# Transformer layer: retention, stick-breaking attention, memory attention, convolutional feed-forward

A Trainium2 kernel in Tile, and a series of changes to it. Each change is traced through the code, then its result is given.

`trunk` unrolls one transformer layer with Python loops; nearly all matmul operands outside retention are split into a high and a low F32R part, and two or three matmuls per block accumulate in a PSUM bank. Retention tiles run as a software pipeline (`part`, `post`, `turn`, `scores`, `mix`, `store`) that `weave`, up to step `NEND`, interleaves with the stick-breaking steps; both write their results to the DRAM tiles `mix_s` and `mixs_s`. `out_proj` loads these, applies `WO`, the residual and the layer norm, and transposes each row tile into `X1`; memory attention then fills `o_s` and `os_s`, and a second `out_proj` fills `X2` for the feed-forward part. Pools hand out slots by tag, and waits between engines are derived from the tile accesses in the order in which the code writes them.

## The inputs

The reference program's inputs, by name, type and shape:

~~~text
x_prompt: float32 [1, 1024, 1024]
x_sample: float32 [1, 32, 1024]
cache_sb_k: float32 [1, 1, 8, 512, 64]
cache_sb_v: float32 [1, 1, 8, 512, 64]
state_ret: float32 [1, 1, 4, 128, 128]
state_ffn_conv: float32 [1, 1, 2, 5632]
cache_mem_k: float32 [1, 1, 4, 256, 256]
cache_mem_v: float32 [1, 1, 4, 256, 256]
mem_prompt: float32 [1, 256, 1024]
w_in: float32 [1, 1024, 3584]
w_o: float32 [1, 1024, 1024]
ln1_g: float32 [1, 1024]
ln1_b: float32 [1, 1024]
w_q_mem: float32 [1, 1024, 1024]
w_k_mem: float32 [1, 1024, 1024]
w_v_mem: float32 [1, 1024, 1024]
w_o_mem: float32 [1, 1024, 1024]
ln2_g: float32 [1, 1024]
ln2_b: float32 [1, 1024]
w_up: float32 [1, 1024, 5632]
conv_w: float32 [1, 3, 5632]
conv_b: float32 [1, 5632]
w_down: float32 [1, 2816, 1024]
ln3_g: float32 [1, 1024]
ln3_b: float32 [1, 1024]
~~~

## The kernel

This version passes the check below. Parts that the changes do not touch are left out, as marked.

~~~python
import math
from contextlib import ExitStack
import numpy as np
import concourse.bass as bass
import concourse.tile as tile
from concourse import mybir
from concourse._compat import with_exitstack
F32 = mybir.dt.float32
F32R = mybir.dt.float32r
AF = mybir.ActivationFunctionType
ALU = mybir.AluOpType
PSUM = bass.MemoryType.PSUM
D = 1024
KT = 8
NP = 1024
NS = 32
NT = NP + NS
NCH = 3
CWS = (384, 384, 288)
CO = (0, 384, 768)
RH = 4
SBH = 8
SDH = 64
PAST = 512
NMEM = 256
MH = 4
MDH = 256
DFF = 2816
NF = DFF // 128
LN_EPS = 1e-5
RMS_EPS = 1e-6
ALPHA = 2.0 ** 0.25
C_COS, C_SIN, C_QD, C_KD, C_MASK, C_INV, C_VAL, C_ID = 0, 576, 1152, 1156, 1160, 1288, 1320, 1352
C_W = 1480
GAMMA = [1.0 - 2.0 ** (-5.0 - h) for h in range(RH)]
# ... lines 36 to 57 left out
def trunk(ctx: ExitStack, tc: tile.TileContext, I, O):
    nc = tc.nc
    ET = ctx.enter_context
    dma = nc.sync.dma_start
    dma_out = nc.sync.dma_start
    def pool(name, space=None, side=None):
        kw = {"space": space} if space is not None else {}
        if side:
            kw["side"] = side
        return tc.tile_pool(name=name, bufs=1, reuse_waits="tile", **kw)
    dr = ET(tc.tile_pool(name="dr", bufs=1, space=bass.MemoryType.DRAM))
    qT_s = dr.tile([512, NT], F32, name="qT_s")
    mix_s = dr.tile([8, 128, KT, 128], F32, name="mix_s")
    mixs_s = dr.tile([128, KT, NS], F32, name="mixs_s")
    o_s = dr.tile([8, 128, KT, 128], F32, name="o_s")
    os_s = dr.tile([128, KT, NS], F32, name="os_s")
    x1_s = dr.tile([NT, D], F32, name="x1_s")
    x2_s = dr.tile([NT, D], F32, name="x2_s")
    cpool = ET(tc.tile_pool(name="cpool", bufs=1))
    wp = ET(tc.tile_pool(name="wp", bufs=9))
    rawp = ET(tc.tile_pool(name="rawp", bufs=4))
    xa = ET(tc.tile_pool(name="xa", bufs=1))
    ident = cpool.tile([128, 128], F32, name="ident")
    mhalf = cpool.tile([128, 1], F32, name="mhalf")
    nc.gpsimd.memset(mhalf, -0.5)
    def raw_tile(shape, name):
        return rawp.tile(shape, F32, name=name, tag="raw")
    def split(raw, hi, lo):
        nc.scalar.copy(hi, raw)
        nc.vector.tensor_tensor(out=lo, in0=raw, in1=hi.bitcast(F32), op=ALU.subtract)
    def load_w(src, shape, name):
        raw = raw_tile(shape, "r" + name)
        dma(out=raw, in_=src)
        hi = wp.tile(shape, F32R, name=name + "h", tag="w")
        lo = wp.tile(shape, F32R, name=name + "l", tag="w")
        split(raw, hi, lo)
        return hi, lo
    def rsqrt(out, var, eps):
        nc.gpsimd.tensor_scalar(out=out, in0=var, scalar1=eps, scalar2=None, op0=ALU.add)
        nc.gpsimd.tensor_tensor(out=out, in0=out, in1=mhalf[:out.shape[0]], op=ALU.pow)
    def mm(out, lhsT, rhs, start, stop):
        nc.tensor.matmul(out, lhsT, rhs, start=start, stop=stop)
    def activations(name):
        return [xa.tile([128, KT, 2, w], F32R, name=f"{name}{c}", tag=f"xc{c}") for c, w in enumerate(CWS)]
    def weave(main, side):
        tm, ts = sum(c for c, _ in main), sum(c for c, _ in side)
        side, dm, ds = list(side), 0.0, 0.0
        for c, f in main:
            f()
            dm += c
            while side and ds + 0.5 * side[0][0] <= dm / tm * ts:
                ds += side[0][0]
                side.pop(0)[1]()
        for _, f in side:
            f()
    PARTS = ((0, 3), (3, 6), (6, 8))
    def feat_chunk(acc, wh, wl, X, ks=(0, KT)):
        for k in range(*ks):
            xh, xl = X(k)
            mm(acc, wh[:, k], xh, k == 0, False)
            mm(acc, wh[:, k], xl, False, False)
            mm(acc, wl[:, k], xh, False, k == KT - 1)
    def chunk_of(XC, c):
        return lambda k: (XC[c][:, k, 0], XC[c][:, k, 1])
    def fold_sample(out, acc):
        nc.scalar.copy(out, acc[32:64, :out.shape[1]])
        nc.vector.tensor_tensor(out=out, in0=acc[0:32, :out.shape[1]], in1=out, op=ALU.add)
    ps = ET(tc.tile_pool(name="ps", bufs=2, space=PSUM))
    turns = [0]
    def bank(tag, name, shape=(128, 512)):
        return ps.tile(list(shape), F32, name=name, tag=tag)
    def acc_tile():
        turns[0] += 1
        return bank("pa" if turns[0] % 2 else "pb", "acc")
    RP = ExitStack()
    rp_ = RP.enter_context(pool("rp", side="right"))
    SBP = ExitStack()
    sb = SBP.enter_context(pool("sb"))
    def acc1():
        return bank("pa", "acc1")
    def tr_tile():
        return bank("pc", "tr")
    XC = activations("x")
    def load_x(c, js=range(4)):
        for j in js:
            raw = sb.tile([128, 2, CWS[c]], F32, name=f"rx{c}_{j}", tag="fb"[j % 2], bufs=2)
            dma(out=raw, in_=I[f"xT{c}"][:, 2 * j:2 * j + 2])
            split(raw, XC[c][:, 2 * j:2 * j + 2, 0], XC[c][:, 2 * j:2 * j + 2, 1])
    def qk_chunk(m, w, c):
        st = {}
        def part(p):
            if p == 0:
                st["acc"] = acc1()
            acc = st["acc"]
            feat_chunk(acc[:, :CWS[c]], w[m][0], w[m][1], chunk_of(XC, c), PARTS[p])
            if p == 2:
                ev = rp_.tile([128, 512], F32, name="ev", tag="ev", bufs=2)
                nc.scalar.copy(ev[:, :CWS[c]], acc[:, :CWS[c]])
                dst = qT_s if m < 4 else O["kT"]
                dma_out(out=dst[128 * (m % 4):128 * (m % 4) + 128, CO[c]:CO[c] + CWS[c]], in_=ev[:, :CWS[c]])
        return [(len(range(*PARTS[p])) * 3 * CWS[c] * 0.00042, lambda p=p: part(p)) for p in range(3)]
    first = {}
    raw = raw_tile([128, KT, 128], "rwqk0")
    first[0] = tuple(wp.tile([128, KT, 128], F32R, name="wqk0" + x, tag="w") for x in "hl")
# ... lines 162 to 175 left out
    cst = rp_.tile([128, C_ID], F32, name="cst")
    dma(out=cst, in_=I["consts"][:, 0:C_ID])
    dma(out=ident, in_=I["consts"][:, C_ID:C_ID + 128])
    xs = rp_.tile([128, KT, 64], F32R, name="xs")
# ... lines 180 to 192 left out
    for t in range(9):
# ... lines 194 to 196 left out
        ev = rp_.tile([128, 512], F32, name="ev", tag="ev", bufs=2)
# ... lines 198 to 202 left out
    def retention_weights(h):
        return [load_w(I["wret"][h, u], [128, 2, 512], f"wr{h}_{u}") for u in range(4)]
    RW, RS = {}, {}
    def retention_tile(h, t):
        n = 128 if t < 8 else NS
        st = {}
        def load():
            if t == 8:
                RW[h] = retention_weights(h)
                RS[h, 8] = rp_.tile([128, 128], F32, name="S0", tag="S0", bufs=1)
                dma(out=RS[h, 8], in_=I["state_ret"][h])
        def part(p):
            if p == 0:
                st["acc"] = acc1()
            token_tile(st["acc"], RW[h], t, PARTS[p])
        def post():
            if t < 8:
                src = st["acc"]
            else:
                src = rp_.tile([128, 512], F32, name="ev", tag="ev", bufs=2)
# ... lines 223 to 225 left out
            ra = rp_.tile([128, 2, 2, 64], F32, name="ra", tag="ra", bufs=2)
            rb = rp_.tile([128, 2, 2, 64], F32, name="rb", tag="rb", bufs=1)
            for i, cc in ((0, C_QD), (1, C_KD)):
                v_in = src[:n, 128 * i:128 * i + 128].rearrange("p (a b) -> p a b", a=2)
                sc = cst[:n, cc + h:cc + h + 1]
                nc.vector.scalar_tensor_tensor(out=ra[:n, i], in0=v_in, scalar=sc, in1=cosb,
                                               op0=ALU.mult, op1=ALU.mult)
                nc.vector.scalar_tensor_tensor(out=rb[:n, i], in0=v_in, scalar=sc, in1=sinb,
                                               op0=ALU.mult, op1=ALU.mult)
            sg = rp_.tile([128, 128], F32, name="sg", tag="sg", bufs=3)
            nc.scalar.activation(sg[:n], src[:n, 384:512], AF.Sigmoid)
            vr = rp_.tile([128, 128], F32, name="vr", tag="vr", bufs=2)
            nc.scalar.copy(vr[:n], src[:n, 256:384])
            nc.vector.scalar_tensor_tensor(out=sg[:n], in0=src[:n, 384:512], scalar=math.sqrt(128.0), in1=sg[:n],
                                           op0=ALU.mult, op1=ALU.mult)
            nc.gpsimd.tensor_tensor(out=ra[:n, :, 0], in0=ra[:n, :, 0], in1=rb[:n, :, 1], op=ALU.subtract)
            nc.gpsimd.tensor_tensor(out=ra[:n, :, 1], in0=ra[:n, :, 1], in1=rb[:n, :, 0], op=ALU.add)
            st.update(vr=vr, sg=sg, q=ra[:n, 0].rearrange("p a b -> p (a b)"), k=ra[:n, 1].rearrange("p a b -> p (a b)"))
        def turn():
            tr = tr_tile()
            nc.tensor.transpose(tr[:, 0:n], st["q"], ident[:n, :n])
            nc.tensor.transpose(tr[:, 128:128 + n], st["k"], ident[:n, :n])
            qk = rp_.tile([128, 2, 128], F32, name="qk", tag="qk", bufs=2)
            nc.scalar.copy(qk[:, :, :n], tr[:, 0:256].rearrange("p (a b) -> p a b", a=2)[:, :, :n])
            st.update(qT=qk[:, 0, :n], kT=qk[:, 1, :n])
        def scores():
            rp = bank("pd", "rps")
            mm(rp[:n, 0:n], st["kT"], st["qT"], True, True)
            sm = rp_.tile([128, 128], F32, name="sm", tag="sm", bufs=1)
            nc.vector.tensor_tensor(out=sm[:n, :n], in0=rp[:n, 0:n], in1=cst[:n, C_MASK:C_MASK + n], op=ALU.mult)
            st.update(rp=rp, sm=sm)
        def mix():
            S = RS.get((h, t))
            rp, sm, vr, sg = st["rp"], st["sm"], st["vr"], st["sg"]
            mm(rp[:n, 128:256], sm[:n, :n], vr[:n], True, S is None)
            if S is not None:
                mm(rp[:n, 128:256], st["qT"], S, False, True)
            mm(rp[:, 256:384], st["k"], vr[:n], True, True)
            ss = rp_.tile([128, 1], F32, name="ss", tag="ss", bufs=2)
            nc.scalar.activation(vr[:n], rp[:n, 128:256], AF.Square, accum_out=ss[:n])
            nc.vector.tensor_tensor(out=sg[:n], in0=rp[:n, 128:256], in1=sg[:n], op=ALU.mult)
            cdec = GAMMA[h] ** n
            S_new = rp_.tile([128, 128], F32, name="S", tag="S", bufs=2)
            if S is None:
                nc.vector.tensor_scalar(out=S_new, in0=rp[:, 256:384], scalar1=cdec, scalar2=None, op0=ALU.mult)
            else:
                nc.gpsimd.tensor_scalar(out=S, in0=S, scalar1=cdec, scalar2=None, op0=ALU.mult)
                nc.vector.scalar_tensor_tensor(out=S_new, in0=rp[:, 256:384], scalar=cdec, in1=S,
                                               op0=ALU.mult, op1=ALU.add)
            RS[h, t + 1] = S_new
            if t >= 7:
                dma_out(out=O["st_p" if t == 7 else "st_s"][h], in_=S_new)
            rsqrt(ss[:n], ss[:n], 128.0 * RMS_EPS)
            nc.scalar.activation(sg[:n], sg[:n], AF.Copy, scale=ss[:n])
        def store():
            tr2 = tr_tile()
            nc.tensor.transpose(tr2[:, 0:n], st["sg"][:n], ident[:n, :n])
            ro = rp_.tile([128, 128], F32, name="ro", tag="ro", bufs=2)
            nc.scalar.copy(ro[:, :n], tr2[:, 0:n])
            dma_out(out=mix_s[t, :, h] if t < 8 else mixs_s[:, h], in_=ro[:, :n])
        return dict(load=load, part=part, post=post, turn=turn, scores=scores, mix=mix, store=store, n=n)
    def retention_steps(tiles):
        T = [retention_tile(h, t) for h, t in tiles]
        N = len(T)
        out = []
        get = lambda i: T[i] if 0 <= i < N else None
        for i in range(N + 3):
            cur, one, two, three = get(i), get(i - 1), get(i - 2), get(i - 3)
            def step(p, cur=cur, one=one, two=two, three=three):
                if p == 0:
                    if three:
                        three["store"]()
                    if cur:
                        cur["load"]()
                        cur["part"](0)
                    if two:
                        two["mix"]()
                elif p == 1:
                    if cur:
                        cur["part"](1)
                    if one:
                        one["turn"]()
                else:
                    if cur:
                        cur["part"](2)
                        cur["post"]()
                    if one:
                        one["scores"]()
            for p in range(3):
                out.append((2.0 if cur else 0.4, lambda p=p, step=step: step(p)))
        return out
    def z_tile():
        return bank("pb", "z")
    def pv_tile():
        return bank("pd", "pv")
    def fold_o(pv, e, w):
        ot = sb.tile([128, 256], F32, name="ot", tag="ot", bufs=2)
        sl = slice(64 * e, 64 * e + 64)
        nc.scalar.copy(ot[sl, :w], pv[64:128, :w])
        nc.vector.tensor_tensor(out=ot[sl, :w], in0=pv[0:64, :w], in1=ot[sl, :w], op=ALU.add)
        return ot[sl, :w]
    def dup_load(raw, src):
        dma(out=raw[0:64], in_=src)
        dma(out=raw[64:128], in_=src)
    def stick_head(hd):
        m, e = hd // 2, hd % 2
        rows = slice(64 * hd, 64 * hd + 64)
        H, F, AT = {}, {}, {}
        def prepare():
# ... lines 335 to 337 left out
            dup_load(kr, O["kT"][rows, 0:NP])
            vr = raw_tile([128, 8, 64], f"vr{hd}")
            dma(out=vr, in_=O["v"][0:NP, rows].rearrange("(t p) d -> p t d", p=128))
            q = sb.tile([128, NP], F32R, name="sq_", tag="sbq", bufs=2)
            nc.scalar.copy(q, qr)
            nc.vector.tensor_tensor(out=q[64:128], in0=qr[64:128], in1=q[64:128].bitcast(F32), op=ALU.subtract)
            kh = sb.tile([128, 1088], F32R, name="kh", tag="kst", bufs=3)
            kl = sb.tile([128, 1088], F32R, name="kl", tag="kst", bufs=3)
            split(kr, kh[:, :NP], kl[:, :NP])
            v = sb.tile([128, 10, 128], F32R, name="v", tag="sbv", bufs=2)
            split(vr, v[:, 0:8, 0:64], v[:, 0:8, 64:128])
            H.update(q=q, kh=kh, kl=kl, v=v)
        def score(i):
# ... lines 351 to 354 left out
            f = sb.tile([128, NP], F32, name="f", tag="f", bufs=2)
            b = sb.tile([128, NP], F32, name="b", tag="b", bufs=2)
# ... lines 357 to 373 left out
        def turn(i, g):
            half = i % 2
            if half == 0 and g == 0:
                for gg in range((i + 5) // 4):
                    AT[gg] = tuple(sb.tile([128, 4, 256], F32R, name=x, tag="at", bufs=4) for x in ("ath", "atl"))
# ... lines 379 to 388 left out
            split(src, ah[:, 0:j1 - j0, dsl], al[:, 0:j1 - j0, dsl])
        def value(i):
            pv = pv_tile()
            for j in range(i + 1):
                ah, al = AT[j // 4]
                mm(pv[:, :256], H["v"][:, j], ah[:, j % 4], j == 0, False)
                mm(pv[:, :256], H["v"][:, j], al[:, j % 4], False, j == i)
            o = fold_o(pv, e, 256)
            dma_out(out=mix_s[i - 1:i + 1, 64 * e:64 * e + 64, 4 + m].rearrange("t p c -> p t c"),
                    in_=o.rearrange("p (t c) -> p t c", t=2))
        blocks = []
        for i in range(8):
            tv = [(0.7 * min(4, i + 1 - 4 * g), lambda i=i, g=g: turn(i, g)) for g in range((i + 4) // 4)]
            if i % 2:
                tv.append((0.25 * (i + 1), lambda i=i: value(i)))
            blocks.append(((0.6 * (i + 1), lambda i=i: score(i)), tv))
        return (2.0, prepare), blocks
    NK = PAST + NS
    def stick_sample(m):
        H = {}
        def prepare():
# ... lines 410 to 414 left out
            qr = sb.tile([128, 2, NS], F32, name="qrs", tag="qrs", bufs=1)
            for half in range(2):
                dma(out=qr[64 * half:64 * half + 64], in_=qT_s[128 * m:128 * m + 128, NP:NT].rearrange("(e d) t -> d e t", e=2))
            vr = raw_tile([128, 5, 2, 64], f"cvr{m}")
            dma(out=vr[:, 0:4].rearrange("p t e d -> p t (e d)"), in_=I["cv"][m])
            dma(out=vr[:NS, 4].rearrange("p e d -> p (e d)"), in_=O["v"][NP:NT, 128 * m:128 * m + 128])
            kh = sb.tile([128, 2, NK], F32R, name="kh", tag="kst", bufs=3)
            kl = sb.tile([128, 2, NK], F32R, name="kl", tag="kst", bufs=3)
            split(kr, kh, kl)
            v = sb.tile([128, 5, 2, 128], F32R, name="v", tag="sbv", bufs=2)
            split(vr[:, 0:4], v[:, 0:4, :, 0:64], v[:, 0:4, :, 64:128])
            split(vr[:NS, 4], v[:NS, 4, :, 0:64], v[:NS, 4, :, 64:128])
            q = sb.tile([128, 2, 64], F32R, name="qs", tag="qs", bufs=1)
            nc.gpsimd.memset(q.bitcast(F32), 0.0)
# ... lines 429 to 433 left out
        def score():
            q, kh, kl = H["q"], H["kh"], H["kl"]
            f = sb.tile([128, NP], F32, name="f", tag="f", bufs=2)
            b = sb.tile([128, NP], F32, name="b", tag="b", bufs=2)
# ... lines 438 to 450 left out
        def turn():
            b = H["b"]
            tr = tr_tile()
            ah = sb.tile([128, 5, 64], F32R, name="ath", tag="at", bufs=4)
            al = sb.tile([128, 5, 64], F32R, name="atl", tag="at", bufs=4)
# ... lines 456 to 461 left out
        def value():
# ... lines 463 to 469 left out
            o = sb.tile([NS, 2, 64], F32, name="os", tag="os", bufs=1)
# ... lines 471 to 475 left out
        def store():
            tr = tr_tile()
            nc.tensor.transpose(tr[:, :NS], H["o"].rearrange("p e d -> p (e d)"), ident[:NS, :NS])
            ot = sb.tile([128, 256], F32, name="ot", tag="ot", bufs=2)
            nc.scalar.copy(ot[:, :NS], tr[:, :NS])
            dma_out(out=mixs_s[:, 4 + m], in_=ot[:, :NS])
        return (2.0, prepare), [((2.5, score), [(1.5, turn), (1.5, value), (0.3, store)])]
    def stick_steps():
        jobs = []
        for m in range(4):
            jobs += [stick_head(2 * m), stick_head(2 * m + 1), stick_sample(m)]
        out = [jobs[0][0]]
        turns, value, late = [], [], []
        for n, (_, blocks) in enumerate(jobs):
            for i, (score, rest) in enumerate(blocks):
                out.append(score)
                out += late + turns
                k = 1 if len(blocks) == 1 else len(rest) - i % 2
                late, (turns, value) = value, (rest[:k], rest[k:])
                if i == max(0, len(blocks) - 4) and n + 1 < len(jobs):
                    out.append(jobs[n + 1][0])
        return out + late + turns + value
    QW = {}
    def load_qk(m):
        QW[m] = load_w(I["wqk"][m], [128, KT, 128], f"wqk{m}")
    main = []
    for m in (2, 6, 3, 7):
        main.append((0.01, lambda m=m: load_qk(m)))
        for c in range(NCH):
            main += qk_chunk(m, QW, c)
    ret = retention_steps([(h, t) for h in range(RH) for t in (8, 0, 1, 2, 3, 4, 5, 6, 7)])
    NEND = 3 * 31
    weave(main + ret[:NEND], stick_steps())
    SBP.close()
    a8 = ET(tc.tile_pool(name="a8", bufs=8, reuse_waits="tile"))
    def load_wo(src, name, k, in_w=False):
        if in_w:
            return load_w(src[128 * k:128 * k + 128], [128, D], f"{name}{k}")
        raw = raw_tile([128, D], f"r{name}{k}")
        dma(out=raw, in_=src[128 * k:128 * k + 128])
        w = a8.tile([128, 2, D], F32R, name=f"{name}{k}", tag="a8")
        split(raw, w[:, 0], w[:, 1])
        return w[:, 0], w[:, 1]
    WO = []
    for j, (_, f) in enumerate(ret[NEND:]):
        if j % 2 == 0 and len(WO) < KT:
            WO.append(load_wo(I["wo"], "wo", len(WO)))
        f()
    RP.close()
    def layer_norm(p, r, n, g, b, out, junk=None, halves=1):
        rs = p.tile([128, 1], F32, name="rs", tag="rs", bufs=3)
        if junk is None:
            st = p.tile([128, 2, 6], F32, name="st", tag="st", bufs=3)
            for s in range(2):
                nc.vector.bn_stats(out=st[:n, s], in_=r[:n, 512 * s:512 * s + 512])
            mv = p.tile([128, 2], F32, name="mv", tag="mv", bufs=3)
            nc.vector.bn_aggr(out=mv[:n], in_=st[:n])
            shift, op = mv[:n, 0:1], ALU.subtract
            rsqrt(rs[:n], mv[:n, 1:2], LN_EPS)
        else:
            mv = p.tile([128, 2], F32, name="mv", tag="mv", bufs=3)
            nc.scalar.activation(junk[:n, :D], r[:n], AF.Copy, scale=-1.0 / D, accum_out=mv[:n, 0:1])
            shift, op = mv[:n, 0:1], ALU.add
            nc.scalar.activation(junk[:n, :D], r[:n], AF.Square, bias=shift, accum_out=mv[:n, 1:2])
            nc.gpsimd.tensor_scalar(out=mv[:n, 1:2], in0=mv[:n, 1:2], scalar1=1.0 / D, scalar2=None, op0=ALU.mult)
            rsqrt(rs[:n], mv[:n, 1:2], LN_EPS)
        nc.vector.scalar_tensor_tensor(out=r[:n], in0=r[:n], scalar=shift, in1=g[:n], op0=op, op1=ALU.mult)
        for s in range(halves):
            cs = slice(D // halves * s, D // halves * (s + 1))
            nc.vector.scalar_tensor_tensor(out=out[:n, cs], in0=r[:n, cs], scalar=rs[:n], in1=b[:n, cs],
                                           op0=ALU.mult, op1=ALU.add)
    def load_gb(t, i):
        for j, nm in enumerate(("g", "b")):
            dma(out=t[:, j], in_=I[f"ln{i}_{nm}"].partition_broadcast(128))
        return t[:, 0], t[:, 1]
    def out_proj(p, W, src, src_s, resid, lni, XT, x_out, m_slot):
        g, b = load_gb(p.tile([128, 2, D], F32, name="gb"), lni)
        def transposes(t, n, r):
            off = 128 * (t % 3) if t < 8 else 256
            dst = XT[min(t // 3, 2)]
            for gq in range(2):
                tr = bank("pc", "trx", (128, 4, 128))
                for j in range(4):
                    k = 4 * gq + j
                    nc.tensor.transpose(tr[:, j, :n], r[:n, 128 * k:128 * k + 128], ident[:n, :n])
                ks = slice(4 * gq, 4 * gq + 4)
                split(tr[:, :, :n], dst[:, ks, 0, off:off + n], dst[:, ks, 1, off:off + n])
        pending = None
        for t in (0, 1, 2, 3, 4, 5, 8, 6, 7):
            n = 128 if t < 8 else NS
            rows = slice(128 * t, 128 * t + n)
            mr = raw_tile([128, KT, n], f"mr{lni}_{t}")
            dma(out=mr, in_=src[t] if t < 8 else src_s)
            xr = raw_tile([128, D], f"xr{lni}_{t}")
            dma(out=xr[:n], in_=resid[rows])
            mh, ml, both = m_slot(n)
            split(mr, mh, ml)
            r = p.tile([128, D], F32, name="r", tag="r", bufs=3)
            for s in range(2):
                cs = slice(512 * s, 512 * s + 512)
                acc = acc_tile()
                for k in range(KT):
                    wh, wl = W[k]
                    if t < 8:
                        mm(acc, mh[:, k], wh[:, cs], k == 0, False)
                        mm(acc, mh[:, k], wl[:, cs], False, False)
                        mm(acc, ml[:, k], wh[:, cs], False, k == KT - 1)
                    else:
                        mm(acc[:64], both[:, k], wh[:, cs], k == 0, False)
                        mm(acc[:64], both[:, k], wl[:, cs], False, k == KT - 1)
                if t < 8:
                    nc.vector.scalar_tensor_tensor(out=r[:, cs], in0=xr[:, cs], scalar=ALPHA, in1=acc,
                                                   op0=ALU.mult, op1=ALU.add)
                else:
                    fold_sample(r[:NS, cs], acc)
                    nc.vector.scalar_tensor_tensor(out=r[:NS, cs], in0=xr[:NS, cs], scalar=ALPHA, in1=r[:NS, cs],
                                                   op0=ALU.mult, op1=ALU.add)
            if pending:
                transposes(*pending)
            layer_norm(p, r, n, g, b, r)
            dma_out(out=x_out[rows], in_=r[:n])
            pending = (t, n, r)
        return lambda: transposes(*pending)
    def w_slots(n):
        if n == 128:
            return tuple(wp.tile([128, KT, 128], F32R, name=x, tag="w") for x in ("mh", "ml")) + (None,)
        both = wp.tile([128, KT, 64], F32R, name="ms", tag="w")
        return both[:, :, 0:32], both[:, :, 32:64], both
    def a8_slots(n):
        if n == 128:
            x = a8.tile([128, 2, KT, 128], F32R, name="mhl", tag="a8")
            return x[:, 0], x[:, 1], None
        both = a8.tile([128, KT, 64], F32R, name="ms", tag="a8")
        return both[:, :, 0:32], both[:, :, 32:64], both
    X1 = activations("x1")
    P2 = ExitStack()
    last_transposes = out_proj(P2.enter_context(pool("p2", side="right")), WO, mix_s, mixs_s, I["x"], 1, X1, x1_s, w_slots)
    MT = []
    def mem_t(k):
        return MT[k // 4][0][:, k % 4], MT[k // 4][1][:, k % 4]
    def load_mem_t(g):
        raw = raw_tile([128, 4, NMEM], f"rmt{g}")
        dma(out=raw, in_=I["memT"][g])
        x = a8.tile([128, 2, 4, NMEM], F32R, name=f"mta{g}", tag="a8")
        split(raw, x[:, 0], x[:, 1])
        return x[:, 0], x[:, 1]
    def kv_store(acc, dst_h, dst_l, out):
        ev = p3.tile([128, 256], F32, name="ev3", tag="ev3", bufs=2)
        nc.scalar.copy(ev, acc)
        nc.vector.tensor_copy(out=dst_h, in_=ev)
        nc.vector.tensor_tensor(out=dst_l, in0=ev, in1=dst_h.bitcast(F32), op=ALU.subtract)
        dma_out(out=out, in_=ev)
    def acc3():
        return bank("pa", "acc3")
    def memory_kv(h):
        st = {}
        def keys(d, p):
            if d == 0 and p == 0:
                st["kv"] = KV[h] = a8.tile([128, 2, 4, 256], F32R, name="kv", tag="a8")
            kv = st["kv"]
            m = 2 * h + d
            if p == 0:
                st["w"] = load_w(I["wkm"][m], [128, KT, 128], f"wkm{m}")
                st["acc"] = acc3()
            acc = st["acc"]
            feat_chunk(acc[:, :NMEM], *st["w"], mem_t, (4 * p, 4 * p + 4))
            if p == 1:
                kv_store(acc[:, :NMEM], kv[:, 0, d], kv[:, 1, d], O["mkT"][128 * m:128 * m + 128])
        def values(u, t):
            if u == 0 and t == 0:
                st["accs"] = [acc3(), acc3()]
            accs, kv = st["accs"], st["kv"]
            if t == 0:
                st["w"] = load_w(I["wvm"][h, u], [128, 4, 256], f"wvm{h}_{u}")
            wh, wl = st["w"]
            for j in range(4):
                k = 4 * u + j
                mh, ml = (x[:, 128 * t:128 * t + 128] for x in mem_t(k))
                mm(accs[t][:, :256], mh, wh[:, j], k == 0, False)
                mm(accs[t][:, :256], mh, wl[:, j], False, False)
                mm(accs[t][:, :256], ml, wh[:, j], False, k == KT - 1)
            if u == 1:
                kv_store(accs[t][:, :256], kv[:, 0, 2 + t], kv[:, 1, 2 + t],
                         O["mv"][128 * t:128 * t + 128, MDH * h:MDH * h + MDH])
        return ([(1.3, lambda d=d, p=p: keys(d, p)) for d in range(2) for p in range(2)],
                [(1.3, lambda u=u, t=t: values(u, t)) for u in range(2) for t in range(2)])
    def cached_kv(h):
        raw = raw_tile([128, 4, 256], f"ckv{h}")
        dma(out=raw[:, 0:2], in_=I["cmk"][h])
        dma(out=raw[:, 2:4], in_=I["cmv"][h].rearrange("(t p) d -> p t d", p=128))
        kv = a8.tile([128, 2, 4, 256], F32R, name="kvs", tag="a8")
        split(raw, kv[:, 0], kv[:, 1])
        return kv
    KV, KVS, QM, WQ = {}, {}, {}, {}
    def q_chunk(h, c):
        st = {}
        def half(d, p):
            if p == 0 and c == 0:
                WQ[h, d] = load_w(I["wqm"][2 * h + d], [128, KT, 128], f"wqm{h}_{d}")
            if d == 0 and p == 0:
                QM[h, c] = a8.tile([128, 2, 2, CWS[c]], F32R, name="qm", tag="a8")
            q = QM[h, c]
            if p == 0:
                st["acc"] = acc3()
            acc = st["acc"]
            feat_chunk(acc[:, :CWS[c]], *WQ[h, d], chunk_of(X1, c), PARTS[p])
            if p == 2:
                split(acc[:, :CWS[c]], q[:, d, 0], q[:, d, 1])
        return [(len(range(*PARTS[p])) * 3 * CWS[c] * 0.00042, lambda d=d, p=p: half(d, p))
                for d in range(2) for p in range(3)]
    def memory_steps(h, tiles):
        sample = tiles[0] == 8
        w = NS if sample else 128 * len(tiles)
        T, st = {}, {}
        def scores(ti):
            t = tiles[ti]
            n = 128 if t < 8 else NS
            if ti == 0:
                st["kv"] = KVS[h] if sample else KV[h]
                st["pT"] = p3.tile([128, 2, 2, 384], F32R, name="pT", tag="pT", bufs=2)
# ... lines 696 to 699 left out
            q = QM[h, c]
            sc = bank("pb", "sc", (128, 256))
            for d in range(2):
                mm(sc[:n], q[:, d, 0, cs], kv[:, 0, d], d == 0, False)
                mm(sc[:n], q[:, d, 0, cs], kv[:, 1, d], False, False)
                mm(sc[:n], q[:, d, 1, cs], kv[:, 0, d], False, d == 1)
            mx = p3.tile([128, 1], F32, name="mx", tag="mx", bufs=3)
            nc.vector.reduce_max(out=mx[:n], in_=sc[:n], axis=mybir.AxisListType.X)
            nc.vector.tensor_scalar(out=mx[:n], in0=mx[:n], scalar1=-0.0625, scalar2=None, op0=ALU.mult)
            ex = p3.tile([128, 256], F32, name="ex", tag="ex", bufs=3)
            sm = p3.tile([128, 1], F32, name="sm3", tag="sm3", bufs=3)
            nc.scalar.activation(ex[:n], sc[:n], AF.Exp, scale=0.0625, bias=mx[:n], accum_out=sm[:n])
            nc.vector.reciprocal(out=sm[:n], in_=sm[:n])
            nc.vector.tensor_scalar(out=ex[:n], in0=ex[:n], scalar1=sm[:n], scalar2=None, op0=ALU.mult)
            T[ti] = ex
        def turn(ti):
            n = 128 if tiles[ti] < 8 else NS
            pT = st["pT"]
            tr = bank("pc", "tr3", (128, 2, 128))
            for j in range(2):
                nc.tensor.transpose(tr[:, j, :n], T[ti][:n, 128 * j:128 * j + 128], ident[:n, :n])
            split(tr[:, :, :n], pT[:, 0, :, 128 * ti:128 * ti + n], pT[:, 1, :, 128 * ti:128 * ti + n])
        def values(m):
            kv, pT = st["kv"], st["pT"]
            if sample:
                if m == 0:
                    ov = bank("pd", "ov", (128, 256))
                    for j in range(2):
                        mm(ov[:NS], pT[:, 0, j, :NS], kv[:, 0, 2 + j], j == 0, False)
                        mm(ov[:NS], pT[:, 0, j, :NS], kv[:, 1, 2 + j], False, False)
                        mm(ov[:NS], pT[:, 1, j, :NS], kv[:, 0, 2 + j], False, j == 1)
                    ex = p3.tile([128, 256], F32, name="ex", tag="ex", bufs=3)
                    nc.scalar.copy(ex[:NS], ov[:NS])
                    st["ov"] = ex
                else:
                    tr = bank("pc", "tr3", (128, 2, NS))
                    for j in range(2):
                        nc.tensor.transpose(tr[:, j], st["ov"][:NS, 128 * j:128 * j + 128], ident[:NS, :NS])
                    ot = p3.tile([128, 2, 384], F32, name="ot3", tag="ot3", bufs=1)
                    nc.scalar.copy(ot[:, :, :NS], tr)
                    dma_out(out=os_s[:, 2 * h:2 * h + 2], in_=ot[:, :, :NS])
                return
            if m == 0:
                st["ot"] = p3.tile([128, 2, 384], F32, name="ot3", tag="ot3", bufs=1)
            ot = st["ot"]
            ov = bank("pd", "ov", (128, 384))
            ms = slice(128 * m, 128 * m + 128)
            for j in range(2):
                mm(ov[:, :w], kv[:, 0, 2 + j, ms], pT[:, 0, j, :w], j == 0, False)
                mm(ov[:, :w], kv[:, 0, 2 + j, ms], pT[:, 1, j, :w], False, False)
                mm(ov[:, :w], kv[:, 1, 2 + j, ms], pT[:, 0, j, :w], False, j == 1)
            nc.scalar.copy(ot[:, m, :w], ov[:, :w])
            dma_out(out=o_s[tiles[0]:tiles[-1] + 1, :, 2 * h + m].rearrange("t p c -> p t c"),
                    in_=ot[:, m, :w].rearrange("p (t c) -> p t c", c=128))
        return ([(0.65, lambda i=i: scores(i)) for i in range(len(tiles))],
                [(0.25, lambda i=i: turn(i)) for i in range(len(tiles))],
                [(0.003 * w, lambda m=m: values(m)) for m in range(2)])
    def cache_step(h):
        KVS[h] = cached_kv(h)
    late = []
    def attention_of(h, c):
        if c < 2:
            sc, tu, va = memory_steps(h, (3 * c, 3 * c + 1, 3 * c + 2))
            steps, rest = [sc[0], sc[1], tu[0], sc[2], tu[1]], [tu[2]] + va
        else:
            s0, t0, v0 = memory_steps(h, (8,))
            sc, tu, va = memory_steps(h, (6, 7))
            steps = [(0.1, lambda: cache_step(h)), s0[0], sc[0], t0[0], sc[1], tu[0], v0[0]]
            rest = [tu[1], v0[1]] + va
        steps = steps[:1] + [x for pair in zip(late + [None] * 9, steps[1:]) for x in pair if x] + late[len(steps) - 1:]
        late[:] = rest
        return steps
    MKV = [memory_kv(h) for h in range(MH)]
    for _, f in q_chunk(0, 0):
        f()
    last_transposes()
    P2.close()
    P3 = ExitStack()
    p3 = P3.enter_context(pool("p3", side="right"))
    for _, f in q_chunk(0, 1):
        f()
    MT += [load_mem_t(g) for g in range(2)]
    for _, f in MKV[0][0] + MKV[0][1]:
        f()
    side, WM = attention_of(0, 0) + attention_of(0, 1), []
    for h in range(MH):
        for c in range(NCH):
            if h == 0 and c < 2:
                continue
            main = q_chunk(h, c)
            if h == 0:
                main += MKV[1][0] + MKV[1][1]
            elif c < 2 and h + 1 < MH:
                main += MKV[h + 1][c]
            weave(main, side)
            side = attention_of(h, c)
            if h == MH - 1:
                WM += [load_wo(I["wom"], "wom", k, k > 4) for k in ((0, 1), (2, 3), (4, 5, 6, 7))[c]]
    for _, f in side + late:
        f()
    P3.close()
    X2 = activations("x2")
    with pool("p3b", side="right") as p3b:
        out_proj(p3b, WM, o_s, os_s, x1_s, 2, X2, x2_s, a8_slots)()
    p4 = ET(pool("p4", side="right"))
    UW = NT + 4
    HW = NT + 2
    cw = p4.tile([128, 2 * NF, 4], F32, name="cw")
    dma(out=cw, in_=I["conv"])
    cstate = p4.tile([128, 2 * NF, 2], F32, name="cstate")
    dma(out=cstate, in_=I["cstate"])
    cout = p4.tile([128, 2 * NF, 4], F32, name="cout")
    ACC = [a8.tile([128, 2, D], F32, name=f"accd{i}", tag="a8") for i in range(5)]
    def conv_half(m):
        wh, wl = load_w(I["wup"][m], [128, KT, 128], f"wup{m}")
        u = p4.tile([128, UW], F32, name="u", tag="u", bufs=2)
        nc.gpsimd.memset(u[:, 0:2], 0.0)
        nc.gpsimd.tensor_copy(out=u[:, NP + 2:NP + 4], in_=cstate[:, m])
        for c in range(NCH):
            acc = acc_tile()
            feat_chunk(acc[:, :CWS[c]], wh, wl, chunk_of(X2, c))
            np_ = min(CWS[c], NP - CO[c])
            nc.scalar.copy(u[:, 2 + CO[c]:2 + CO[c] + np_], acc[:, :np_])
# ... lines 823 to 826 left out
        cv = p4.tile([128, HW], F32, name="cv", tag="cv", bufs=2)
# ... lines 828 to 834 left out
    HID, WD = {}, {}
    def gate(i, ca):
        nc.scalar.activation(ca, ca, AF.Silu)
    def hidden(i, ca, cg):
        nc.vector.tensor_tensor(out=ca, in0=ca, in1=cg, op=ALU.mult)
        if i < NF - 1:
            hid = a8.tile([128, 2, NP], F32R, name="hid", tag="a8")
        else:
            hid = xa.tile([128, 2, NP], F32R, name="hid", tag="xc0")
        hs = p4.tile([128, 64], F32R, name="hs", tag="hs", bufs=4)
        split(ca[:, :NP], hid[:, 0], hid[:, 1])
        split(ca[:, NP + 2:HW], hs[:, 0:32], hs[:, 32:64])
        HID[i] = (hid, hs)
    def down(tiles, t, first, banks=("pd", "pc")):
        n = 128 if t < 8 else NS
        if first:
            xr = raw_tile([128, D], f"x2r{t}")
            dma(out=xr[:n], in_=x2_s[128 * t:128 * t + n])
        for s in range(2):
            dn = bank(banks[s], "dn")
# ... lines 855 to 871 left out
            if t == 8:
                fs = p4.tile([128, 512], F32, name="fs", tag="fs", bufs=1)
                nc.scalar.copy(fs[:NS], dn[32:64])
                nc.vector.tensor_tensor(out=a, in0=a, in1=fs[:NS], op=ALU.add)
    def load_wd(i):
        WD[i] = load_w(I["wdown"][128 * i:128 * i + 128], [128, D], f"wd{i}")
    pending = None
    for i in range(NF):
        ca = conv_half(i)
        gate(i, ca)
        if pending:
            for t in range(9):
                down(pending, t, pending[0] == 0)
            pending = None
        cg = conv_half(NF + i)
        hidden(i, ca, cg)
        load_wd(i)
        if i % 2 and i < NF - 3:
            pending = (i - 1, i)
    dma_out(out=O["cout"], in_=cout)
    g3, b3 = load_gb(xa.tile([128, 2, D], F32, name="gb3", tag="xc1"), 3)
    for j, t in enumerate((8, 0, 1, 2, 3, 4, 5, 6, 7)):
# ... lines 894 to 896 left out
        junk = p4.tile([128, HW], F32, name="junk", tag="cv", bufs=2) if t in (8, 0, 1, 2, 3, 4, 5) else None
# ... lines 898 to 902 left out
OUTS = {"y": (NT, D), "kT": (512, NT), "v": (NT, 512), "st_p": (RH, 128, 128), "st_s": (RH, 128, 128),
        "cout": (128, 2 * NF, 4), "mkT": (D, NMEM), "mv": (NMEM, D)}
def lay_out(i):
# ... lines 906 to 909 left out
    def kblocks(w, kk, nb):
        K, N = w.shape
        return c(w.reshape(K // (128 * kk), kk, 128, N // nb, nb).transpose(3, 0, 2, 1, 4))
    def mtiles(w):
        return kblocks(w, 8, 128)[:, 0]
# ... lines 915 to 919 left out
    return {
# ... lines 921 to 931 left out
        "wvm": kblocks(a["w_v_mem"][0], 4, 256),
        "wo": c(a["w_o"][0]),
        "wqm": mtiles(a["w_q_mem"][0]),
        "cmk": c(cmk.transpose(0, 2, 1).reshape(MH, 2, 128, NMEM).transpose(0, 2, 1, 3)),
# ... lines 936 to 943 left out
def gather(r):
    c = np.ascontiguousarray
    kT = r["kT"].reshape(SBH, SDH, NT).transpose(0, 2, 1)
    v = r["v"].reshape(NT, SBH, SDH).transpose(1, 0, 2)
    co = r["cout"].transpose(2, 1, 0).reshape(4, 2 * DFF)
    mk = r["mkT"].reshape(MH, MDH, NMEM).transpose(0, 2, 1)
    mv = r["mv"].reshape(NMEM, MH, MDH).transpose(1, 0, 2)
    out = (r["y"][None, :NP], r["y"][None, NP:], kT[None, None, :, :NP], v[None, None, :, :NP],
           r["st_p"][None, None], co[None, None, :2], mk[None, None], mv[None, None],
           kT[None, None, :, NP:], v[None, None, :, NP:], r["st_s"][None, None], co[None, None, 2:])
    return tuple(c(o) for o in out)
def build(nc, arrays):
    I = {k: nc.dram_tensor("in_" + k, v.shape, F32, kind="ExternalInput").ap() for k, v in arrays.items()}
    O = {k: nc.dram_tensor("out_" + k, s, F32, kind="ExternalOutput").ap() for k, s in OUTS.items()}
    with tile.TileContext(nc) as tc:
        trunk(tc, I, O)
def kernel(**inputs):
    import concourse.bacc as bacc
    from concourse.bass_utils import run_bass_kernel_spmd
    nc = bacc.Bacc("TRN2", target_bir_lowering=False, num_devices=1)
    arrays = lay_out(inputs)
    build(nc, arrays)
    r = run_bass_kernel_spmd(nc, [{"in_" + k: v for k, v in arrays.items()}], core_ids=[0])
    return gather({k: r.results[0]["out_" + k] for k in OUTS})
~~~

## The check

Each version is built for the chip and then run in the instruction-level simulator with its race detector on. The run must end, and the outputs must be finite and agree with the reference within bounds. A version can fail by a data race (a PSUM bank conflict among them), a semaphore race, a deadlock, NaN or inf, wrong values, a read of memory that it has not written, or a refusal by the build. The simulator fills memory that was never written with NaN and refuses most reads of bytes that still belong to an earlier tile. Tile gives a tile its slot at its first write; tiles of one tag take their slots in the order in which the code first writes them, while other ready work may be reordered; a deadlock over slots is found when the kernel is built.

## Change 1, to the kernel above

~~~diff
--- before.py
+++ after.py
@@ -232,7 +232,7 @@
                                                op0=ALU.mult, op1=ALU.mult)
                 nc.vector.scalar_tensor_tensor(out=rb[:n, i], in0=v_in, scalar=sc, in1=sinb,
                                                op0=ALU.mult, op1=ALU.mult)
-            sg = rp_.tile([128, 128], F32, name="sg", tag="sg", bufs=3)
+            sg = rp_.tile([128, 128], F32, name="sg", tag="sg", bufs=2)
             nc.scalar.activation(sg[:n], src[:n, 384:512], AF.Sigmoid)
             vr = rp_.tile([128, 128], F32, name="vr", tag="vr", bufs=2)
             nc.scalar.copy(vr[:n], src[:n, 256:384])
@@ -261,8 +261,9 @@
             if S is not None:
                 mm(rp[:n, 128:256], st["qT"], S, False, True)
             mm(rp[:, 256:384], st["k"], vr[:n], True, True)
+            sq = rp_.tile([128, 128], F32, name="sq", tag="sq", bufs=1)
             ss = rp_.tile([128, 1], F32, name="ss", tag="ss", bufs=2)
-            nc.scalar.activation(vr[:n], rp[:n, 128:256], AF.Square, accum_out=ss[:n])
+            nc.scalar.activation(sq[:n], rp[:n, 128:256], AF.Square, accum_out=ss[:n])
             nc.vector.tensor_tensor(out=sg[:n], in0=rp[:n, 128:256], in1=sg[:n], op=ALU.mult)
             cdec = GAMMA[h] ** n
             S_new = rp_.tile([128, 128], F32, name="S", tag="S", bufs=2)
@@ -490,8 +491,7 @@
             for i, (score, rest) in enumerate(blocks):
                 out.append(score)
                 out += late + turns
-                k = 1 if len(blocks) == 1 else len(rest) - i % 2
-                late, (turns, value) = value, (rest[:k], rest[k:])
+                late, (turns, value) = value, (rest, []) if i % 2 == 0 or len(blocks) == 1 else (rest[:-1], rest[-1:])
                 if i == max(0, len(blocks) - 4) and n + 1 < len(jobs):
                     out.append(jobs[n + 1][0])
         return out + late + turns + value
@@ -516,10 +516,8 @@
         w = a8.tile([128, 2, D], F32R, name=f"{name}{k}", tag="a8")
         split(raw, w[:, 0], w[:, 1])
         return w[:, 0], w[:, 1]
-    WO = []
-    for j, (_, f) in enumerate(ret[NEND:]):
-        if j % 2 == 0 and len(WO) < KT:
-            WO.append(load_wo(I["wo"], "wo", len(WO)))
+    WO = [load_wo(I["wo"], "wo", k) for k in range(KT)]
+    for _, f in ret[NEND:]:
         f()
     RP.close()
     def layer_norm(p, r, n, g, b, out, junk=None, halves=1):
@@ -595,7 +593,7 @@
             layer_norm(p, r, n, g, b, r)
             dma_out(out=x_out[rows], in_=r[:n])
             pending = (t, n, r)
-        return lambda: transposes(*pending)
+        transposes(*pending)
     def w_slots(n):
         if n == 128:
             return tuple(wp.tile([128, KT, 128], F32R, name=x, tag="w") for x in ("mh", "ml")) + (None,)
@@ -608,8 +606,8 @@
         both = a8.tile([128, KT, 64], F32R, name="ms", tag="a8")
         return both[:, :, 0:32], both[:, :, 32:64], both
     X1 = activations("x1")
-    P2 = ExitStack()
-    last_transposes = out_proj(P2.enter_context(pool("p2", side="right")), WO, mix_s, mixs_s, I["x"], 1, X1, x1_s, w_slots)
+    with pool("p2", side="right") as p2:
+        out_proj(p2, WO, mix_s, mixs_s, I["x"], 1, X1, x1_s, w_slots)
     MT = []
     def mem_t(k):
         return MT[k // 4][0][:, k % 4], MT[k // 4][1][:, k % 4]
@@ -619,6 +617,8 @@
         x = a8.tile([128, 2, 4, NMEM], F32R, name=f"mta{g}", tag="a8")
         split(raw, x[:, 0], x[:, 1])
         return x[:, 0], x[:, 1]
+    P3 = ExitStack()
+    p3 = P3.enter_context(pool("p3", side="right"))
     def kv_store(acc, dst_h, dst_l, out):
         ev = p3.tile([128, 256], F32, name="ev3", tag="ev3", bufs=2)
         nc.scalar.copy(ev, acc)
@@ -756,27 +756,15 @@
                 [(0.003 * w, lambda m=m: values(m)) for m in range(2)])
     def cache_step(h):
         KVS[h] = cached_kv(h)
-    late = []
     def attention_of(h, c):
         if c < 2:
             sc, tu, va = memory_steps(h, (3 * c, 3 * c + 1, 3 * c + 2))
-            steps, rest = [sc[0], sc[1], tu[0], sc[2], tu[1]], [tu[2]] + va
-        else:
-            s0, t0, v0 = memory_steps(h, (8,))
-            sc, tu, va = memory_steps(h, (6, 7))
-            steps = [(0.1, lambda: cache_step(h)), s0[0], sc[0], t0[0], sc[1], tu[0], v0[0]]
-            rest = [tu[1], v0[1]] + va
-        steps = steps[:1] + [x for pair in zip(late + [None] * 9, steps[1:]) for x in pair if x] + late[len(steps) - 1:]
-        late[:] = rest
-        return steps
+            return [sc[0], sc[1], tu[0], sc[2], tu[1], tu[2]] + va
+        s0, t0, v0 = memory_steps(h, (8,))
+        sc, tu, va = memory_steps(h, (6, 7))
+        return [(0.1, lambda: cache_step(h)), s0[0], sc[0], t0[0], sc[1], tu[0], v0[0], tu[1], v0[1]] + va
     MKV = [memory_kv(h) for h in range(MH)]
-    for _, f in q_chunk(0, 0):
-        f()
-    last_transposes()
-    P2.close()
-    P3 = ExitStack()
-    p3 = P3.enter_context(pool("p3", side="right"))
-    for _, f in q_chunk(0, 1):
+    for _, f in q_chunk(0, 0) + q_chunk(0, 1):
         f()
     MT += [load_mem_t(g) for g in range(2)]
     for _, f in MKV[0][0] + MKV[0][1]:
@@ -795,12 +783,12 @@
             side = attention_of(h, c)
             if h == MH - 1:
                 WM += [load_wo(I["wom"], "wom", k, k > 4) for k in ((0, 1), (2, 3), (4, 5, 6, 7))[c]]
-    for _, f in side + late:
+    for _, f in side:
         f()
     P3.close()
     X2 = activations("x2")
     with pool("p3b", side="right") as p3b:
-        out_proj(p3b, WM, o_s, os_s, x1_s, 2, X2, x2_s, a8_slots)()
+        out_proj(p3b, WM, o_s, os_s, x1_s, 2, X2, x2_s, a8_slots)
     p4 = ET(pool("p4", side="right"))
     UW = NT + 4
     HW = NT + 2
~~~

The change cuts `sg` to two buffers, gives the square its own tile `sq`, loads `WO` up front, runs the last `transposes` inside `out_proj`, and removes the `late` carry from `attention_of`. Two things are to be checked: whether `post` can get an `sg` slot while an earlier tile's `store` is outstanding, and whether every memory-attention step still runs once, in dependency order.

Iteration i emits `store` of tile i-3 and `mix` of tile i-2 in step 0, and `post` of tile i in step 2, where the Sigmoid first writes `sg`. With two slots, tile i takes over from tile i-2, whose last reader is the transpose into `tr2` in step 0 of iteration i+1, emitted after that Sigmoid. The transpose needs the `sg` scaled by `mix` of tile i-2, `ident` and a "pc" bank; the retention tile ahead of it in that tag, `tr` of tile i-1, is emptied by the `qk` copy, and the stick-breaking tiles there read no `sg`. None of this uses tile i's `sg`, so the ready transpose goes ahead and frees the slot. `sq` is never read, so one slot serves.

For c < 2 `attention_of` returns 8 steps: each `tu` follows its `sc`, and `va` comes last. For c = 2 it returns 11: `cache_step` first, `t0[0]` before `v0[0]` before `v0[1]`, `tu[1]` before `va`. `weave` drains its whole side list, and the last loop takes the list of (3, 2). `transposes(*pending)` inside `out_proj` covers t = 7.

Verdict: it passes the check.

Result: the version passed the check.

## Change 2, on top of change 1

~~~diff
--- before.py
+++ after.py
@@ -290,12 +290,10 @@
         N = len(T)
         out = []
         get = lambda i: T[i] if 0 <= i < N else None
-        for i in range(N + 3):
-            cur, one, two, three = get(i), get(i - 1), get(i - 2), get(i - 3)
-            def step(p, cur=cur, one=one, two=two, three=three):
+        for i in range(N + 2):
+            cur, one, two = get(i), get(i - 1), get(i - 2)
+            def step(p, cur=cur, one=one, two=two):
                 if p == 0:
-                    if three:
-                        three["store"]()
                     if cur:
                         cur["load"]()
                         cur["part"](0)
@@ -306,6 +304,8 @@
                         cur["part"](1)
                     if one:
                         one["turn"]()
+                    if two:
+                        two["store"]()
                 else:
                     if cur:
                         cur["part"](2)
@@ -486,15 +486,15 @@
         for m in range(4):
             jobs += [stick_head(2 * m), stick_head(2 * m + 1), stick_sample(m)]
         out = [jobs[0][0]]
-        turns, value, late = [], [], []
+        turns, late = [], []
         for n, (_, blocks) in enumerate(jobs):
             for i, (score, rest) in enumerate(blocks):
                 out.append(score)
                 out += late + turns
-                late, (turns, value) = value, (rest, []) if i % 2 == 0 or len(blocks) == 1 else (rest[:-1], rest[-1:])
+                turns, late = (rest, []) if i % 2 == 0 or len(blocks) == 1 else (rest[:-1], rest[-1:])
                 if i == max(0, len(blocks) - 4) and n + 1 < len(jobs):
                     out.append(jobs[n + 1][0])
-        return out + late + turns + value
+        return out + late + turns
     QW = {}
     def load_qk(m):
         QW[m] = load_w(I["wqk"][m], [128, KT, 128], f"wqk{m}")
~~~

The change moves each retention tile's `store` into the middle step of the iteration that runs its `mix`, and reduces the queues in `stick_steps` to `turns` and `late`. Two things are to be checked: whether `store` transposes `sg` only after `mix` has finished scaling it, and whether each `value(i)` is emitted after every `turn` that writes the `AT` tiles it reads.

In iteration i, step 0 emits `mix` of tile i-2, whose last line scales `sg` with `AF.Copy`, and step 1 emits `store` of the same tile. The transpose therefore has a read-after-write dependence on the scaled `sg`. Tile 35 is `two` at i = 37, the last of N + 2 = 38 iterations, so all 36 stores run. This place holds.

In `stick_steps`, an odd block i leaves `turns = rest[:-1]`, its `turn(i, g)` steps, and `late = rest[-1:]`, its `value(i)`. The next block executes `out += late + turns`, which puts `value(i)` in front of `turn(i, g)`.

Take the first head. Block 1 emits `turn(0, 0)`, which creates `AT[0]` and writes the part for query tile 0. Block 2 emits `score(2)`, then `value(1)`, then `turn(1, 0)`. `value(1)` multiplies by `ah[:, j % 4]`, all 256 columns of `ath`, for two query tiles. The part for query tile 1 has no writer yet, and since `turn(1, 0)` is later in the code, no dependence makes the matmul wait for it. The matmul reads `ath` partly unwritten.

Verdict: it reads memory that it has not written, or goes out of bounds.

Result: the version read memory that it had not written, or went out of bounds.

~~~text
RuntimeError: Attempt to read data for sbuf tensor ath_851 (id: 84) accessed memory that's partially uninitialized
~~~

## Change 3, on top of change 1

~~~diff
--- before.py
+++ after.py
@@ -261,9 +261,8 @@
             if S is not None:
                 mm(rp[:n, 128:256], st["qT"], S, False, True)
             mm(rp[:, 256:384], st["k"], vr[:n], True, True)
-            sq = rp_.tile([128, 128], F32, name="sq", tag="sq", bufs=1)
             ss = rp_.tile([128, 1], F32, name="ss", tag="ss", bufs=2)
-            nc.scalar.activation(sq[:n], rp[:n, 128:256], AF.Square, accum_out=ss[:n])
+            nc.scalar.activation(vr[:n], rp[:n, 128:256], AF.Square, accum_out=ss[:n])
             nc.vector.tensor_tensor(out=sg[:n], in0=rp[:n, 128:256], in1=sg[:n], op=ALU.mult)
             cdec = GAMMA[h] ** n
             S_new = rp_.tile([128, 128], F32, name="S", tag="S", bufs=2)
@@ -290,12 +289,10 @@
         N = len(T)
         out = []
         get = lambda i: T[i] if 0 <= i < N else None
-        for i in range(N + 3):
-            cur, one, two, three = get(i), get(i - 1), get(i - 2), get(i - 3)
-            def step(p, cur=cur, one=one, two=two, three=three):
+        for i in range(N + 2):
+            cur, one, two = get(i), get(i - 1), get(i - 2)
+            def step(p, cur=cur, one=one, two=two):
                 if p == 0:
-                    if three:
-                        three["store"]()
                     if cur:
                         cur["load"]()
                         cur["part"](0)
@@ -306,6 +303,8 @@
                         cur["part"](1)
                     if one:
                         one["turn"]()
+                    if two:
+                        two["store"]()
                 else:
                     if cur:
                         cur["part"](2)
~~~

The change writes the square back into `vr` instead of `sq`, and moves each retention tile's `store` to the middle step of its `mix` iteration, with one iteration fewer. Two things are to be checked: whether both matmuls that read `vr` come before the square overwrites it, and whether `store` runs once per tile, after `mix`, with the two `sg` slots sufficing.

`mix` emits two matmuls with `vr[:n]` as moving operand, into `rp[:n, 128:256]` and `rp[:, 256:384]`, and then the Square that writes `vr[:n]`. The write-after-read dependence holds the Square until both matmuls have read. It takes its input from `rp[:n, 128:256]`; by the Trainium skill's page "PSUM — Partial Sum Buffer", a matmul that starts a group clears written-bits of the bank, not data, so the later start at column 256 leaves these sums intact. No line reads `vr` after `mix`. With two `vr` slots, `post` of tile i in step 2 takes over from tile i-2, whose `mix` stood in step 0.

`store` now stands in step 1, after the `mix` of the same tile in step 0, and waits for the `AF.Copy` that scales `sg`. `two` is tile i-2 for i from 2 to 37, and range(38) covers this, so each of the 36 tiles is stored exactly once; the call is outside `if cur`, so the tail runs too. When `post` of tile i writes `sg` in step 2, the reader of tile i-2 has been emitted, and only tiles i-1 and i hold slots. Two suffice.

Verdict: it passes the check.

Result: the version passed the check.

## Change 4, on top of change 1

~~~diff
--- before.py
+++ after.py
@@ -261,9 +261,8 @@
             if S is not None:
                 mm(rp[:n, 128:256], st["qT"], S, False, True)
             mm(rp[:, 256:384], st["k"], vr[:n], True, True)
-            sq = rp_.tile([128, 128], F32, name="sq", tag="sq", bufs=1)
             ss = rp_.tile([128, 1], F32, name="ss", tag="ss", bufs=2)
-            nc.scalar.activation(sq[:n], rp[:n, 128:256], AF.Square, accum_out=ss[:n])
+            nc.scalar.activation(vr[:n], rp[:n, 128:256], AF.Square, accum_out=ss[:n])
             nc.vector.tensor_tensor(out=sg[:n], in0=rp[:n, 128:256], in1=sg[:n], op=ALU.mult)
             cdec = GAMMA[h] ** n
             S_new = rp_.tile([128, 128], F32, name="S", tag="S", bufs=2)
@@ -306,6 +305,8 @@
                         cur["part"](1)
                     if one:
                         one["turn"]()
+                    if two:
+                        two["store"]()
                 else:
                     if cur:
                         cur["part"](2)
@@ -486,15 +487,15 @@
         for m in range(4):
             jobs += [stick_head(2 * m), stick_head(2 * m + 1), stick_sample(m)]
         out = [jobs[0][0]]
-        turns, value, late = [], [], []
+        pending = []
         for n, (_, blocks) in enumerate(jobs):
             for i, (score, rest) in enumerate(blocks):
                 out.append(score)
-                out += late + turns
-                late, (turns, value) = value, (rest, []) if i % 2 == 0 or len(blocks) == 1 else (rest[:-1], rest[-1:])
+                out += pending
+                pending = rest
                 if i == max(0, len(blocks) - 4) and n + 1 < len(jobs):
                     out.append(jobs[n + 1][0])
-        return out + late + turns + value
+        return out + pending
     QW = {}
     def load_qk(m):
         QW[m] = load_w(I["wqk"][m], [128, KT, 128], f"wqk{m}")
~~~

The change squares into `vr` again, adds a `store` call for `two` beside the existing one for `three`, and replaces the queues in `stick_steps` with one `pending` list. Two things are to be checked: whether the two `sg` slots can serve `post` with a tile's `sg` read by both `store` calls, and whether `pending` keeps each `value` after its `turn` steps within the `at` slots.

Tile i-2 is now stored in step 1 of iteration i as `two`, and again in step 0 of iteration i+1 as `three`. After the `AF.Copy` in `mix` no line writes its `sg`, so both stores send the same values to the same place in `mix_s` or `mixs_s`. `post` of tile i, in step 2 of iteration i, needs the slot whose last reader is the second transpose, emitted later. That transpose needs the finished `sg` of tile i-2, `ident` and a "pc" bank, nothing from tile i's `sg`, and the "pc" tiles ahead of it, the first `tr2` among them, are emptied without it too; as ready work it goes ahead and frees the slot, so no circle forms. The Square into `vr` follows both matmuls that read `vr`.

A head's `rest` lists its `turn(i, g)` steps and then, for odd i, `value(i)`. `pending` keeps that order and is emitted whole after the next score. So `value(i)` follows `turn(i, g)` and precedes `turn(i + 1, 0)`, which makes the next `AT`. A pair of blocks needs at most (6 + 5) // 4 = 2 groups of two tiles, four in all, which the four `at` slots hold.

Verdict: it passes the check.

Result: the version passed the check.

## Change 5, on top of change 3

~~~diff
--- before.py
+++ after.py
@@ -261,8 +261,9 @@
             if S is not None:
                 mm(rp[:n, 128:256], st["qT"], S, False, True)
             mm(rp[:, 256:384], st["k"], vr[:n], True, True)
+            sq = rp_.tile([128, 128], F32, name="sq", tag="sq", bufs=1)
             ss = rp_.tile([128, 1], F32, name="ss", tag="ss", bufs=2)
-            nc.scalar.activation(vr[:n], rp[:n, 128:256], AF.Square, accum_out=ss[:n])
+            nc.scalar.activation(sq[:n], rp[:n, 128:256], AF.Square, accum_out=ss[:n])
             nc.vector.tensor_tensor(out=sg[:n], in0=rp[:n, 128:256], in1=sg[:n], op=ALU.mult)
             cdec = GAMMA[h] ** n
             S_new = rp_.tile([128, 128], F32, name="S", tag="S", bufs=2)
@@ -515,8 +516,10 @@
         w = a8.tile([128, 2, D], F32R, name=f"{name}{k}", tag="a8")
         split(raw, w[:, 0], w[:, 1])
         return w[:, 0], w[:, 1]
-    WO = [load_wo(I["wo"], "wo", k) for k in range(KT)]
-    for _, f in ret[NEND:]:
+    WO = []
+    for j, (_, f) in enumerate(ret[NEND:]):
+        if j % 2 == 0 and len(WO) < KT:
+            WO.append(load_wo(I["wo"], "wo", len(WO)))
         f()
     RP.close()
     def layer_norm(p, r, n, g, b, out, junk=None, halves=1):
@@ -592,7 +595,7 @@
             layer_norm(p, r, n, g, b, r)
             dma_out(out=x_out[rows], in_=r[:n])
             pending = (t, n, r)
-        transposes(*pending)
+        return lambda: transposes(*pending)
     def w_slots(n):
         if n == 128:
             return tuple(wp.tile([128, KT, 128], F32R, name=x, tag="w") for x in ("mh", "ml")) + (None,)
~~~

The change squares into a tile `sq`, spreads the `WO` loads over the remaining retention steps, and makes `out_proj` return its last `transposes` as a closure. Two things are to be checked: whether `ret[NEND:]` has enough steps to load all `KT` entries of `WO`, and whether the last tile's columns of `X1` and `X2` are written before `feat_chunk` reads them.

`ret` has 38 iterations of three steps, 114 in all, and `NEND` is 93, so `ret[NEND:]` has 21 steps. Even j from 0 to 20 gives 11 chances for 8 loads, and `WO` is complete at j = 14. `sq` is written and never read. This place holds.

`out_proj` carries each tile's `transposes` to the next trip through `pending`. Its order ends 8, 6, 7, so t = 7 is still pending when the loop ends, and the function now returns a lambda for it. Both call sites in the version it starts from are bare statements, `out_proj(p2, ...)` and `out_proj(p3b, ...)`, and discard that value. For t = 7, `off` is 128 and `dst` is `XT[2]`, so columns 128:256 of `X1[2]` get no write.

`q_chunk(0, 0)` and `q_chunk(0, 1)` read `X1[0]` and `X1[1]`, filled by tiles 0 to 5. `q_chunk(0, 2)` then reads all 288 columns of `X1[2]`. That tile shares tag `xc2`, with one slot, with the earlier `x` activations, so columns 128:256 still belong to that tile and the read is illegal. `X2[2]` has the same gap, but is read later.

Verdict: it reads memory that it has not written, or goes out of bounds.

Result: the version read memory that it had not written, or went out of bounds.

~~~text
RuntimeError: Attempt to read data for sbuf tensor x12_6281 (id: 892) accessed memory that's potentially conflicting with
  - x2_90 (line 101, id: 10)
~~~
